# A change to a kernel

A Trainium2 kernel in Tile. Each change is traced through the code before it is run; then its result is given, and at the end why.

## The inputs

From the reference program:

~~~python
D_MODEL = 1024
BATCH = 1
SEQ = 2048
DEPTH = 1
DEC_BATCH = 8
DEC_SEQ = 16
PAST_LEN = 1024
CHUNK = 64
Q_BLOCK = 128
D_MIX = D_MODEL
SB_WIDTH = D_MIX // 2
SB_HEAD_DIM = 64
SB_HEADS = SB_WIDTH // SB_HEAD_DIM
HG_WIDTH = D_MIX - SB_WIDTH
HG_HEAD_DIM = 128
HG_HEADS = HG_WIDTH // HG_HEAD_DIM
SPLIT_WIDTHS = [SB_WIDTH] * 4 + [HG_WIDTH] * 4
D_IN = sum(SPLIT_WIDTHS)
DEEPNORM_ALPHA = (2 * DEPTH) ** 0.25
DEEPNORM_BETA = (8 * DEPTH) ** -0.25
LN_EPS = 1e-5
RMS_EPS = 1e-6
kernel_name = "stickbreak_hgrn2_deepnorm_stream_step"
_first_inputs = setup_inputs
_narrow_inputs = setup_inputs
~~~

The reference program's inputs, by name, type and shape:

~~~text
x_prompt: float32 [1, 2048, 1024]
x_sample: float32 [8, 16, 1024]
cache_k: float32 [1, 8, 8, 1024, 64]
cache_v: float32 [1, 8, 8, 1024, 64]
state_s: float32 [1, 8, 4, 128, 128]
w_in: float32 [1, 1024, 4096]
w_out: float32 [1, 1024, 1024]
lb_logits: float32 [2, 512]
hgrn_norm_g: float32 [1, 512]
ln_g: float32 [1, 1024]
ln_b: float32 [1, 1024]
~~~

## The kernel

This version passes the check below. Parts that the changes do not touch are left out, as marked.

~~~python
from contextlib import ExitStack
import numpy as np
import concourse.bass as bass
import concourse.tile as tile
from concourse import mybir
from concourse._compat import with_exitstack
F32 = mybir.dt.float32
F32R = mybir.dt.float32r
U8 = mybir.dt.uint8
AF = mybir.ActivationFunctionType
ALU = mybir.AluOpType
PSUM = bass.MemoryType.PSUM
DRAM = bass.MemoryType.DRAM
P = 128
DM = 1024
KT = DM // P
T = 2048
NB, TS = 8, 16
PAST = 1024
H, DH = 8, 64
HG, DG = 4, 128
ALPHA = 2.0 ** 0.25
LN_EPS = 1e-5
RMS_EPS = 1e-6
LEVELS = (1, 2, 4, 8, 16, 32, 64)
BLK = 32
C0 = -2
W0 = 6
WL = 3
I0 = 2
PRE = 2
NL = LEVELS.index(BLK)
TW = 384
TX = T + P
CW = 512
PASSES = ((0, 8), (8, 12), (12, 16))
NP = H // 2
HRATE = 1.0
SRATE = 0.9
CRATE = 2
ORATE = 0.9
QA, KA, VA, GA, QH, FH, IH, GH = (512 * i for i in range(8))
def constants():
    i = np.arange(P)
    s, t = i[:, None], i[None, :]
    x = s ^ t
    lev = np.stack([(s < t) & (x >= m) & (x < 2 * m) for m in LEVELS[:NL]] + [s == t], 1)
    f = lambda a: np.ascontiguousarray(a, dtype=np.float32)
    c = {
        "ident": f(s == t),
        "ntri": f(np.where(t < s, 0.0, -2.0 ** 66)),
        "levels": f(lev),
        "tri16": f(np.arange(TS)[None, :] < (i % TS)[:, None]),
        "hmask": f((i // TS)[:, None] == np.arange(H)[None, :]),
    }
    return c
@with_exitstack
def stream_step_kernel(ctx: ExitStack, tc: tile.TileContext, x_prompt, x_sample, cache_k, cache_v, state_s,
# ... lines 59 to 62 left out
    ctx.enter_context(tc.manual_schedule())
    mm, act, dve, pool, dma = nc.tensor.matmul, nc.scalar, nc.vector, nc.gpsimd, nc.sync
    ALLOC = lambda name, bufs=1, **k: tc.tile_pool(name=name, bufs=bufs, **({} if "space" in k and k["space"] == DRAM
                                                                             else {"reuse_waits": "tile"}), **k)
    f32 = lambda ap: ap.bitcast(F32)
    cst = ctx.enter_context(ALLOC("cst"))
    scr = ctx.enter_context(ALLOC("scr", space=DRAM))
    ident = cst.tile([P, P], F32, name="ident")
    dma.dma_start(ident, ident_d)
    identr = cst.tile([P, P], F32R, name="identr")
    ntri = cst.tile([P, P], F32R, name="ntri")
    ones = cst.tile([P, P], F32R, name="ones")
    pool.memset(f32(ones), 1.0)
    lev = cst.tile([P, NL + 1, P], U8, name="lev")
    hmask = cst.tile([P, H], F32, name="hmask")
    qT_d = scr.tile([4, P, TX], F32, name="qT_d")
    kT_d = scr.tile([4, P, TX], F32, name="kT_d")
    gT_d = scr.tile([4, P, TX], F32, name="gT_d")
    zn_d = scr.tile([NB * (TS * H * P + TS)], F32, name="zn_d")
    ks_d = scr.tile([P, 512], F32, name="ks_d")
    vs_d = scr.tile([P, 512], F32, name="vs_d")
    v_d = scr.tile([T, 512], F32, name="v_d")
    mx_d = [scr.tile([P, TX], F32, name=f"mx_d{e}") for e in range(KT)]
    nhalf = cst.tile([P, 4], F32, name="nhalf")
    pool.memset(nhalf, -0.5)
    vecs = cst.tile([P, 12], F32, name="vecs")
    lb = cst.tile([P, HG], F32, name="lb")
    oml = cst.tile([P, HG], F32, name="oml")
    ng = vecs[:, 8:12]
    def copy(eng, dst, src):
        if eng is act:
            act.copy(dst, src)
        elif eng is pool:
            pool.tensor_scalar(dst, src, 1.0, None, ALU.mult)
        else:
            eng.tensor_copy(dst, src)
    def split(eng_hi, eng_lo, hi, lo, src):
        copy(eng_hi, hi, src)
        eng_lo.tensor_tensor(lo, src, f32(hi), ALU.subtract)
    late = []
    def defer(fn, n=2):
        late.append([n, fn])
    def tick():
        for d in late:
            d[0] -= 1
        while late and late[0][0] <= 0:
            late.pop(0)[1]()
    def rsqrt(dst, src, scale, eps):
        pool.tensor_scalar(dst, src, scale, eps, ALU.mult, ALU.add)
        pool.tensor_tensor(dst, dst, nhalf[:, :dst.shape[1]], ALU.pow)
    def bc(ap, n):
        return ap.unsqueeze(2).to_broadcast([ap.shape[0], ap.shape[1], n])
    LZ = 3
    LS = 2
    SB = 2 * LZ + 2
    PB = 4
    GO = 1
    jobs = [(p, b0, b1) for b0, b1 in PASSES for p in range(NP)]
    units = []
    first = {}
    for job, (p, b0, b1) in enumerate(jobs):
        first[job] = len(units)
        for qb in range(b0, b1):
            first.setdefault((p, qb // 4), len(units))
            nk = (qb + 1) * P
            for lo in range((nk - 1) // CW * CW, -1, -CW):
                units.append((job, qb, lo, min(lo + CW, nk), lo + CW >= nk, lo == 0))
    NU = len(units)
    NS = 90
    SH0 = pool
    SH1 = dve
    KE = pool
    WE = dve
    SE = dve
    Ks, Vs, Qs, Gs, Os, U = {}, {}, {}, {}, {}, {}
    todo = {}
    later, later2, later3 = [], [], []
    def at(step, fn):
        todo.setdefault(max(step, -LZ - 9), []).append(fn)
    def load_k(job, i):
        p, b0, b1 = jobs[job]
        c = (b1 - 1) // 8 - i
        if c < 0:
            return
        if i == 0:
            Ks[job] = (stk if job else wn).tile([P, T], F32, name="kst", tag="kst" if job else "wh")
        cs = slice(c * 1024, min((c + 1) * 1024, b1 * P))
        dma.dma_start(Ks[job][:, cs], kT_d[p][:, cs])
    def load_v(job, i):
        p, b0, b1 = jobs[job]
        c = (b1 - 1) // 8 - i
        if c < 0:
            return
        if i == 0:
            Vs[job] = stk.tile([P, 16, P], F32, name="vst", tag="vst")
        v0, v1 = c * 8, min((c + 1) * 8, b1)
        dma.dma_start(Vs[job][:, v0:v1], v_d[v0 * P:v1 * P, p * P:(p + 1) * P].rearrange("(b p) c -> p b c", p=P))
    def load_q(p, g):
        if p == g == 0:
            Qs["pre"] = wn.tile([P, 2, 512], F32, name="qr", tag="wl")
        q = Qs["pre"][:, g] if p == 0 and g < 2 else qk.tile([P, 512], F32, name="qr", tag="qr", bufs=3)
        dma.dma_start(q, qT_d[p][:, g * 512:(g + 1) * 512])
        Qs[(p, g)] = q
    hg_ctx, wn_ctx = ExitStack(), ExitStack()
    wn = wn_ctx.enter_context(ALLOC("wn", side="right"))
    with ExitStack() as ph:
        E = lambda *a, **k: ph.enter_context(ALLOC(*a, **k))
        R = lambda *a, **k: hg_ctx.enter_context(ALLOC(*a, side="right", **k))
# ... lines 171 to 177 left out
        st = [[stp.tile([P, P], F32, name=f"st{h}_{j}") for j in range(3)] for h in range(HG)]
        pp = E("pp", 2, space=PSUM)
        pt = R("pt", 2, space=PSUM)
        psc = R("psc", 2, space=PSUM)
        pho = R("pho", 2, space=PSUM)
        x_s = x_sample.rearrange("b t d -> (b t) d")
        TILES = {0: [(0, 384), (384, 384), (768, 384)], 1: [(0, 384), (384, 384), (768, 256)]}
        def tok0(half, t):
            return T if half == 0 and t >= 1024 else half * 1024 + t
        def spans(half, t0, n):
            if half == 0 and t0 + n > 1024:
                return [(0, t0, 1024 - t0), (1024 - t0, T, t0 + n - 1024)]
            return [(0, half * 1024 + t0, n)]
        A = [(KA, 0), (QA, 0), (VA, 0), (GA, 0), (VA, 2), (KA, 1), (QA, 1), (GA, 1),
             (KA, 2), (QA, 2), (GA, 2), (KA, 3), (QA, 3), (GA, 3)]
        order = []
        for half in range(2):
            a = list(A)
            take = [3, 3, 2, 6]
            for h in range(HG):
                if h % 2 == 0:
                    order.append((half, IH, h))
                order += [(half, sec, h) for sec in (FH, QH, GH)]
                order += [(half, *a.pop(0)) for _ in range(take[h])]
        wide = lambda sec: sec in (VA, IH)
        loads = []
        for i, (half, sec, j) in enumerate(order):
            for c in range(2 if wide(sec) else 1):
                loads.append((i, c))
        raws = {}
        nload = [0]
        def load_raw(upto):
            while nload[0] < len(loads) and nload[0] < upto:
# ... lines 211 to 213 left out
                if wide(sec):
                    r = wp.tile([P, 4, 2 * P], F32, name="wr", tag="wr")
                    dma.dma_start(r, w_in[0][c * 512:(c + 1) * 512, c0:c0 + 2 * P].rearrange("(k p) c -> p k c", p=P))
                else:
                    r = wp.tile([P, KT, P], F32, name="wr", tag="wr")
# ... lines 219 to 225 left out
        def split_w(i):
# ... lines 227 to 230 left out
            hi = (wn if w else wp).tile([P, KT, m * P], F32R, name="wh", tag="wh", bufs=1 if w else 2)
            lo = (wn if w else wp).tile([P, KT, m * P], F32R, name="wl", tag="wl", bufs=1 if w else 2)
            for c in range(m):
                load_raw(first_load[i] + c + 1)
                r = raws.pop((i, c))
                n = 4 // m
                for e in range(2):
                    ks, kr = slice(4 * c + n * e, 4 * c + n * e + n), slice(n * e, n * e + n)
                    split(act, dve if i == 0 and e else pool, hi[:, ks], lo[:, ks], r[:, kr])
            wts[i] = hi, lo
        xT = {}
        xraw = {}
        def load_x(half, b):
            if b >= (9 if half == 0 else 8) or (half, b) in xraw:
                return
            r = xr.tile([P, DM], F32, name=f"x{half}_{b}", tag="x")
            t = tok0(half, b * P)
            dma.dma_start(r, x_s if t == T else x_prompt[0, t:t + P, :])
            xraw[(half, b)] = r
        def prep_x(half, i):
            t0, n = TILES[half][i]
            xh = xt.tile([P, KT, TW], F32R, name="xh", tag=f"xh{i}")
            xl = xt.tile([P, KT, TW], F32R, name="xl", tag=f"xl{i}")
            xT[i] = xh, xl
            for b in range(t0 // P, (t0 + n) // P):
# ... lines 256 to 258 left out
                for k4 in range(2):
                    ps = pt.tile([P, 4, P], F32, name="xT", tag="pt")
# ... lines 261 to 267 left out
        def pe_T(i, o, n, w):
            (wh, wl), (xh, xl) = w, xT[i]
            for k in range(KT):
                mm(o, wh[:, k], xh[:, k, :n], start=k == 0, stop=False)
                mm(o, wh[:, k], xl[:, k, :n], start=False, stop=False)
                mm(o, wl[:, k], xh[:, k, :n], start=False, stop=k == KT - 1)
                if k in (2, 5):
                    yield
        def pe_N(i, o, b, w):
            (wh, wl), (xh, xl) = w, xT[i]
            ts = slice(b * P, (b + 1) * P)
            for k in range(KT):
                mm(o, xh[:, k, ts], wh[:, k], start=k == 0, stop=False)
                mm(o, xh[:, k, ts], wl[:, k], start=False, stop=False)
                mm(o, xl[:, k, ts], wh[:, k], start=False, stop=k == KT - 1)
                if k == 3:
                    yield
        def silu_to(dst, o, n, scalar=None):
            sg = ev.tile([P, TW], F32, name="sg", tag="sg", bufs=1)
            act.activation(sg[:, :n], o, AF.Sigmoid)
            if scalar is None:
                dve.tensor_tensor(dst, o, sg[:, :n], ALU.mult)
            else:
                dve.scalar_tensor_tensor(dst, o, scalar, sg[:, :n], ALU.mult, ALU.mult)
        def evac_T(half, sec, j, i, o, n, hg):
# ... lines 293 to 301 left out
            else:
                e = ev.tile([P, TW], F32, name="ev", tag="ev", bufs=3)
# ... lines 304 to 312 left out
        def k_natural(half, j, t0, n, e):
            nb = n // P
            ps = pt.tile([P, 4, P], F32, name="kn", tag="pt")
            for b in range(nb):
                nc.tensor.transpose(ps[:, b], e[:, b * P:(b + 1) * P], ident)
            kn = ev.tile([P, 3, P], F32, name="kn", tag="kn")
            act.copy(kn[:, :nb], ps[:, :nb])
            defer(lambda: k_store(half, j, t0, n, kn))
        def k_store(half, j, t0, n, kn):
            for a, c, m in spans(half, t0, n):
                b0, bn = a // P, m // P
                if c == T:
                    dma.dma_start(ks_d[:, j * P:(j + 1) * P], kn[:, b0])
                    continue
                for hh in range(2):
                    dma.dma_start(k_prompt[0, 0, 2 * j + hh, c:c + m].rearrange("(b p) d -> p b d", p=P),
                                  kn[:, b0:b0 + bn, hh * DH:(hh + 1) * DH])
        def evac_N(half, sec, j, i, b, o, hg):
            t = TILES[half][i][0] + b * P
            if sec == IH:
                for c in range(2):
                    dve.tensor_copy(hg[c][:, t // P], o[:, c * P:(c + 1) * P])
                return
            vt = ev.tile([P, 256], F32, name="vt", tag="kn")
            act.copy(vt, o)
            defer(lambda: v_store(j, tok0(half, t), vt))
        def v_store(j, r0, vt):
            if r0 == T:
                dma.dma_start(vs_d[:, j * P:j * P + 256], vt)
                return
            dma.dma_start(v_d[r0:r0 + P, j * P:j * P + 256], vt)
            v3 = vt.rearrange("t (h d) -> t h d", d=DH)
            dma.dma_start(v_prompt[0, 0, 2 * j:2 * j + 4, r0:r0 + P].rearrange("h t d -> t h d"), v3)
        def hgrn(half, h, hg, t0, nch):
# ... lines 347 to 353 left out
            if smp:
                s0 = xr.tile([P, NB, P], F32, name="s0", tag="x")
                dma.dma_start(s0, state_s[0, :, h].rearrange("b d e -> d b e"))
            kS = hw.tile([P, TW], F32, name="kS", tag="kS")[:, :n]
            dve.tensor_scalar(kS, f, -1.0, 1.0, ALU.mult, ALU.add)
            sc = hw.tile([P, 3, P], F32, name="sc", tag="sc")
            dp = hw.tile([P, TW], F32, name="dp", tag="kN")[:, :n]
            dh = hw.tile([P, TW], F32R, name="dh", tag="dh")[:, :n]
            dl = hw.tile([P, TW], F32R, name="dl", tag="dl")[:, :n]
# ... lines 363 to 366 left out
            def scores(k):
                ps = psc.tile([P, 4, P], F32, name="ps", tag="ps")
                for c in range(k):
                    mm(ps[:, c], ch(kS, c), ch(q, c), start=True, stop=True)
                return ps[:, :k]
            tot = f
            tot16 = None
            for li, m in enumerate(LEVELS):
# ... lines 375 to 377 left out
                else:
                    ps = psc.tile([P, 4, P], F32, name="ps", tag="ps")
# ... lines 380 to 383 left out
                def keep_scores():
                    if m < BLK:
                        dve.copy_predicated(sc[:, :k], lev[:, li:li + 1].to_broadcast([P, k, P]), ps)
                        return
                    for s0_ in range(0, P, 2 * m):
                        dve.tensor_copy(sc[s0_:s0_ + m, :k, s0_ + m:s0_ + 2 * m], ps[s0_:s0_ + m, :k, :m])
# ... lines 390 to 396 left out
                nt = hw.tile([P, TW // 2 // m], F32, name=f"tot{m}", tag=f"tot{m}")[:, :nn // (2 * m)]
# ... lines 398 to 406 left out
            ps = psc.tile([P, 4, P], F32, name="ps", tag="ps")[:, :nch]
# ... lines 408 to 410 left out
            pk = pt.tile([P, 4, P], F32, name="pk", tag="pt")
            for c in range(nch):
                nc.tensor.transpose(pk[:, c], ch(kS, c), ident)
            kN = hw.tile([P, 3, P], F32, name="kN", tag="kN")
            act.copy(kN[:, :nch], pk[:, :nch])
            if smp:
                qz = xr.tile([P, NB, P], F32, name="qz", tag="x")
# ... lines 418 to 421 left out
            po = pho.tile([P, 4, P], F32, name="po", tag="po")
            pu = pt.tile([P, 4, P], F32, name="pu", tag="pt")
# ... lines 424 to 426 left out
            tmp = hw.tile([P, 2, P], F32, name="stt", tag="stt")
# ... lines 428 to 442 left out
            if smp:
                c = npr
                mm(po[:, c], sc[:, c], iv(c), start=True, stop=False)
                for b in range(NB):
                    mm(po[:, c], qz[:, b], s0[:, b], start=False, stop=b == NB - 1)
            ms = hw.tile([P, 4], F32, name="ms", tag="ms")
            mo = hw.tile([P, 3, P], F32, name="mo", tag="mo")
            for c in range(nch):
                act.activation(mo[:, c], po[:, c], AF.Square, accum_out=ms[:, c:c + 1])
            yield
            rs = hw.tile([P, 4], F32, name="rs", tag="rs")
            rsqrt(rs[:, :nch], ms[:, :nch], 1.0 / DG, RMS_EPS)
            yield
            on = hw.tile([P, 3, P], F32, name="on", tag="on", bufs=1)
            dve.tensor_tensor(on[:, :nch], po[:, :nch], bc(rs[:, :nch], P), ALU.mult)
            yield
            pq = pt.tile([P, 4, P], F32, name="pq", tag="pt")
            for c in range(nch):
                nc.tensor.transpose(pq[:, c], on[:, c], ident)
            dve.tensor_tensor(mo[:, :nch], pq[:, :nch], g.rearrange("p (c t) -> p c t", t=P), ALU.mult)
            mf = mo.rearrange("p c t -> p (c t)")
            for a, c, m in spans(half, t0, n):
                defer(lambda a=a, c=c, m=m: dma.dma_start(mx_d[4 + h][:, c:c + m], mf[:, a:a + m]), 2)
            if half == 1 and t0 + n == 1024:
                dma.dma_start(s_prompt[0, 0, h], st[h][(c0 // 3 + 3 * half + 1) % 3])
            if smp:
# ... lines 469 to 472 left out
                for b in range(NB):
                    if b % 4 == 0:
                        pb = psc.tile([P, 4, P], F32, name="pb", tag="ps")
                        mm(pb, kN[:, npr], iz[:, b:b + 4], start=True, stop=True)
                    o = npr * P // TS + b
                    dve.scalar_tensor_tensor(s0[:, b], s0[:, b], tot16[:, o:o + 1], pb[:, b % 4], ALU.mult, ALU.add)
                defer(lambda: dma.dma_start(s_sample[0, :, h].rearrange("b d e -> d b e"), s0), 2)
        def small():
            levf = xr.tile([P, NB, P], F32, name="levf", tag="x")[:, :NL + 1]
            dma.dma_start(levf, levels_d)
            dma.dma_start(hmask, hmask_d)
            vraw = xr.tile([12, P], F32, name="vraw", tag="x")
            dma.dma_start(vraw[0:8, :], lb_logits.rearrange("r (h p) -> (r h) p", p=P))
            dma.dma_start(vraw[8:12, :], hgrn_norm_g[0].rearrange("(h p) -> h p", p=P))
            nt_raw = xr.tile([P, P], F32, name="nt_raw", tag="x")
# ... lines 488 to 492 left out
            pv = pt.tile([P, 512], F32, name="pv", tag="pt")
            nc.tensor.transpose(pv[:, :12], vraw, ident[:12, :12])
            dve.tensor_copy(vecs, pv[:, :12])
            mx = cst.tile([P, HG], F32, name="lbmx")
            ee = cst.tile([P, 2, HG], F32, name="lbe")
            den = cst.tile([P, HG], F32, name="lbd")
# ... lines 499 to 506 left out
        chains = []
        credit = [0.0]
        def step_chain():
            if not chains:
                return False
            g = chains.pop(0)
            done = next(g[1], 0) == 0
            if not done:
                chains.insert(min(1, len(chains)), g)
            return True
        RATE = HRATE
        prep = []
        def run_prep(n):
            while prep and n:
                if next(prep[0], 0) == 0:
                    prep.pop(0)
                else:
                    n -= 1
        def weave(rate):
            tick()
            run_prep(1)
            credit[0] = min(credit[0] + rate, 2.0)
            while credit[0] >= 1.0 and step_chain():
                credit[0] -= 1.0
        def drain(upto):
            while any(c[0] <= upto for c in chains):
                step_chain()
                tick()
        def gen1(g):
            for _ in g:
                yield 1
# ... lines 538 to 548 left out
        for i, (half, sec, j) in enumerate(order):
            hg = None
            if sec == IH:
                drain(4 * half + j - 2)
                for c in range(2):
                    ihs[j + c] = hp.tile([P, 9, P], F32, name="hi", tag="hi", bufs=3)
                hg = [ihs[j], ihs[j + 1]]
            elif sec in (FH, QH, GH):
                if sec == FH:
                    drain(4 * half + j - 2)
                    hgs[j] = {a: hp.tile([P, 3 * TW], F32, name=f"h{a}", tag=f"h{a}") for a in "qfg"}
                    hgs[j]["i"] = ihs[j]
                hg = hgs[j]
            w = wts.pop(i)
            last = i + 1 < len(order) and order[i + 1][0] != half
            if i == len(order) - 1:
                load_k(0, 0)
# ... lines 566 to 571 left out
            for ti, (t0, n) in enumerate(TILES[half]):
                if wide(sec):
                    for b in range(n // P):
                        ps = pp.tile([P, 512], F32, name="pj", tag="pj")
# ... lines 576 to 580 left out
                else:
                    ps = pp.tile([P, 512], F32, name="pj", tag="pj")
                    o = ps[:, :n]
                    for _ in pe_T(ti, o, n, w):
                        weave(RATE)
                    if i == 1 and ti == 0:
                        next(consts, None)
                    for a in pend:
                        k_natural(*a)
                    pend = []
                    kn = evac_T(half, sec, j, ti, o, n, hg)
                    if kn:
                        pend.append(kn)
                    weave(RATE)
                if ti == (i == 0):
                    split_w(i + 1)
                elif ti == 1 and i + 2 < len(order):
                    load_raw(first_load[i + 2] + 2)
                if last:
                    prep.append(gen1(prep_x(1, ti)))
            if i == 0:
                next(consts)
            if sec == GH:
                for t0, n in TILES[half]:
                    chains.append((4 * half + j, gen1(hgrn(half, j, hg, t0, n // P))))
        for a in pend:
            k_natural(*a)
        for _ in range(4):
            tick()
    with ExitStack() as ph:
        E = lambda *a, **k: ph.enter_context(ALLOC(*a, **k))
        stk = E("stk", 2)
        qk = E("qk", 2)
        row = E("row", 2)
        fix = E("fix")
        wtp = E("wtp", 4)
        pz = E("pz", 2, space=PSUM)
        one = []
        smp_ctx = ExitStack()
        skr = smp_ctx.enter_context(ALLOC("skr"))
        tri16 = fix.tile([P, TS], F32, name="tri16")
        dma.dma_start(tri16, tri16_d)
        NK = 4
        keeps = [fix.tile([P, CW + 1], F32, name=f"keep{i}") for i in range(NK)]
        for t in keeps:
            pool.memset(t[:, CW:CW + 1], 1.0)
        SC = DH ** -0.5
        cnt = [0]
        def new_keep(ks):
            cnt[0] += 1
            return ks[cnt[0] % len(ks)]
        def scan(kp, wd, carry, pr):
            kr = kp[:, CW - wd:CW + 1][:, ::-1]
            by = one[0].to_broadcast([P, wd + 1]) if one else kr
            dve.tensor_tensor_scan(pr[:, CW - wd:CW + 1][:, ::-1], kr, by, carry, ALU.mult, ALU.bypass)
        def load_g(p, g):
            gt = qk.tile([P, 512], F32, name="gt", tag="gt", bufs=3)
            dma.dma_start(gt, gT_d[p][:, g * 512:(g + 1) * 512])
            Gs[(p, g)] = gt
        for job, (p, b0, b1) in enumerate(jobs):
            n0 = first[job] - LZ
            for i in range(2):
                if job:
                    at(n0 - 5 + 2 * i, lambda j=job, i=i: load_k(j, i))
                at(n0 + i if job else -99, lambda j=job, i=i: load_v(j, i))
            for g in range(b0 // 4, b1 // 4):
                n1 = first[(p, g)] - LZ
                if job:
                    at(n1 - 4, lambda p=p, g=g: load_q(p, g))
                at(n1 + GO if job else -99, lambda p=p, g=g: load_g(p, g))
        def z_part(u):
            if u >= NU or u < 0:
                return
            job, qb, lo, hi, top, bot = units[u]
            wd = hi - lo
            q, k = Qs[(jobs[job][0], qb // 4)], Ks[job]
            q0 = qb % 4 * P
            zs = [pz.tile([P, CW], F32, name="z", tag="pz") for _ in range(2)]
            if top:
                for z in zs:
                    mm(z[:, wd - P:wd], identr, ntri, start=True, stop=False, skip_group_check=True)
            for a, z in enumerate(zs):
                r = slice(a * DH, (a + 1) * DH)
                mm(z[:, :wd], q[r, q0:q0 + P], k[r, lo:hi], start=not top, stop=True, skip_group_check=True)
            for a, z in enumerate(zs):
                s = row.tile([P, CW], F32, name="s", tag="s", bufs=SB)
                act.activation(s[:, :wd], z[:, :wd], AF.Sigmoid, scale=SC)
                kp = new_keep(keeps)
                if a == 0 or u >= NS:
                    act.activation(kp[:, CW - wd:CW], z[:, :wd], AF.Sigmoid, scale=-SC)
                else:
                    later.append(lambda kp=kp, s=s: KE.tensor_scalar(kp[:, CW - wd:CW], s[:, :wd], -1.0, 1.0,
                                                                     ALU.mult, ALU.add))
                U[(u, a)] = [s, kp]
        def s_part(u, a):
            if u >= NU or u < 0:
                return
            job, qb, lo, hi, top, bot = units[u]
            wd = hi - lo
            s, kp = U[(u, a)]
            pr = row.tile([P, CW + 1], F32, name="pr", tag="pr", bufs=PB)
            scan(kp, wd, 1.0 if top else U[(u - 1, a)][1], pr)
            pool.tensor_tensor(s[:, :wd], s[:, :wd], pr[:, CW - wd + 1:CW + 1], ALU.mult)
            U[(u, a)] = [s, pr[:, CW - wd:CW - wd + 1]]
        WT = {}
        def t_part(u, a):
            if u < 0:
                return
            job, qb, lo, hi, top, bot = units[u]
            nw = hi - lo
            pt_ = pw.tile([P, 512], F32, name="wt", tag="pw")
            th = wtp.tile([P, 512], F32, name="wh", tag="wh")
            for x in range(0, nw, P):
                nc.tensor.transpose(pt_[:, x:x + P], U[(u, a)][0][:, x:x + P], ident)
            copy(act, th[:, :nw], pt_[:, :nw])
            WT[(u, a)] = th
        def c_part(u):
            if u < 0 or u >= NU:
                return
            job, qb, lo, hi, top, bot = units[u]
            p = jobs[job][0]
            if top:
                Os[p] = pa.tile([P, 512], F32, name="po", tag="po")
            o, v, n = Os[p], Vs[job], (hi - lo) // P
            th = [WT.pop((u, a)) for a in range(2)]
            for x in range(n):
                for a in range(2):
                    r = slice(a * DH, (a + 1) * DH)
                    mm(o[r, :P], v[:, lo // P + x, r], th[a][:, x * P:(x + 1) * P],
                       start=top and x == 0, stop=bot and x == n - 1)
            if bot:
                finish(p, qb)
        mos = {}
        def finish(p, qb):
            po, gt, e = Os.pop(p), Gs[(p, qb // 4)], qb % 2
            if e == 0:
                mos[p] = qk.tile([P, 2, P], F32, name="mo", tag="mo", bufs=3)
            mo = mos[p]
            later.append(lambda: dve.tensor_tensor(mo[:, e], po[:, :P], gt[:, qb % 4 * P:(qb % 4 + 1) * P], ALU.mult))
            def store():
                dma.dma_start(mx_d[p][:, (qb - 1) * P:(qb + 1) * P], mo)
                done.add((p, qb // 2))
            if e:
                defer(store, 4)
        def sample_init():
            dma.dma_start(qs, qT_d[:, :, T:].rearrange("a p t -> p a t"))
            dma.dma_start(ks, kT_d[:, :, T:].rearrange("a p t -> p a t"))
            yield
            load_ks(0, 1)
            dma.dma_start(vs, vs_d)
            dma.dma_start(gs, gT_d[:, :, T:].rearrange("a p t -> p a t"))
            for t in qbd:
                pool.memset(t, 0.0)
            for _ in range(I0):
                yield
            for g in range(2):
                zn = px.tile([P, 4, P], F32, name="zn", tag="px")
                for i in range(4):
                    a = slice(g * DH, g * DH + DH)
                    mm(zn[:, i], qs[a, i], ks[a, i], start=True, stop=True)
                s = sk.tile([P, CW], F32, name="ss", tag="ss", bufs=2)
                act.activation(s.rearrange("p (h t) -> p h t", t=P), zn, AF.Sigmoid, scale=SC)
# ... lines 743 to 745 left out
            for h in range(H):
                o = (h % 2 * 4 + h // 2) * P
                dma.dma_start(snc[h * TS:(h + 1) * TS], zv[:, :, o:o + TS].rearrange("b t s -> t b s"))
            later.append(lambda: pool.tensor_tensor(snc, snc, tri16.unsqueeze(1).to_broadcast([P, NB, TS]), ALU.mult))
        kraws, vraws = {}, {}
        def load_ks(b, c):
            if b >= NB:
                return
            t = skr.tile([P, 4, H, DH], F32, name="kr", tag="kr", bufs=2)
            dma.dma_start(t, cache_k[0, b, :, c * CW:(c + 1) * CW].rearrange("h (p j) d -> p j h d", j=4))
            kraws[(b, c)] = t
        def load_vs(b, c, jh):
            t = sk.tile([P, H, 2, DH], F32, name="vr", tag="vr", bufs=4)
            dma.dma_start(t, cache_v[0, b, :, c * CW:(c + 1) * CW].rearrange(
                "h (p j) d -> p h j d", j=4)[:, :, 2 * jh:2 * jh + 2])
            vraws[(b, c, jh)] = t
        rows = {}
        def sample_k(b, c):
            qb = qbd[b % 2]
            cs = slice(b * TS, (b + 1) * TS)
            if c == 1:
                for a, eng in ((0, act), (1, dve)):
                    copy(eng, qb[a * DH:(a + 1) * DH, :, a * TS:(a + 1) * TS], qs[a * DH:(a + 1) * DH, :, cs])
                sn = sk.tile([P, P], F32, name="sn", tag="sn")
                pool.memset(sn, 0.0)
                pool.tensor_copy(sn[:, cs], snc[:, b])
                rows[b] = sn
            load_ks(*((b, 0) if c == 1 else (b + 1, 1)))
            kr = kraws.pop((b, c))
            ks_ = []
            for p in range(4):
                pk = px.tile([P, 4, P], F32, name="pk", tag="px")
                for j in range(4):
                    nc.tensor.transpose(pk[:, j], kr[:, j, 2 * p:2 * p + 2].rearrange("p h d -> p (h d)"), ident)
                kt = sk.tile([P, 4, P], F32, name="kt", tag="kt", bufs=4)
                act.copy(kt, pk)
                ks_.append(kt)
                yield
            yield
            zs = px.tile([P, 4, P], F32, name="zs", tag="px")
            for p in range(4):
                mm(zs[32 * p:32 * p + 32], qb[:, p], ks_[p], start=True, stop=True)
            yield
            s = sk.tile([P, CW], F32, name="ss", tag="ss", bufs=2)
# ... lines 790 to 794 left out
        def row_keep(s, wd, name):
            kp = skeeps[name]
            SE.tensor_scalar(kp[:, CW - wd:CW], s, -1.0, 1.0, ALU.mult, ALU.add)
            return kp
        def row_scan(kp, wd, carry):
            pr = sk.tile([P, CW + 1], F32, name="spr", tag="spr", bufs=2)
            scan(kp, wd, carry, pr)
            return pr
        def w_t(w, nj, tag, bufs):
            pt_ = px.tile([P, 4, P], F32, name="swt", tag="px")
            for j in range(nj):
                nc.tensor.transpose(pt_[:, j], w[:, j], ident)
            wt_ = sk.tile([P, nj, P], F32, name=tag, tag=tag, bufs=bufs)
            copy(act, wt_, pt_[:, :nj])
            return wt_
        so = {}
        def sample_r(b, c):
            s = rows.pop((b, c))
            kp = row_keep(s, CW, 0)
            if c == 1:
                sn = rows.pop(b)
                kn = row_keep(sn, P, 1)
            yield
            yield
            if c == 1:
                pn = row_scan(kn, P, 1.0)
                rows["carry"] = pn[:, CW - P:CW - P + 1]
                wn = sk.tile([P, 1, P], F32, name="swn", tag="swn")
# ... lines 823 to 828 left out
            w = sk.tile([P, 4, P], F32, name="sw", tag="sw", bufs=2)
# ... lines 830 to 833 left out
        def sample_v(b, c):
            w = rows.pop("w")
            if c == 1:
                rows["tn"] = w_t(rows.pop("n"), 1, "swN", 1)
            yield
            rows[("t", c)] = w_t(w, 4, "swT", 3)
            yield
            yield
            if c == 1:
                return
            tn, t1, t0 = rows.pop("tn"), rows.pop(("t", 1)), rows.pop(("t", 0))
            blocks = [(tn[:, 0], lambda p: vs[:, p * P:(p + 1) * P])]
            for cc, t in ((1, t1), (0, t0)):
                for j in range(4):
                    v = vraws.pop((b, cc, j // 2)) if j % 2 else vraws[(b, cc, j // 2)]
                    blocks.append((t[:, j], lambda p, v=v, j=j: v[:, 2 * p:2 * p + 2, j % 2]))
            o = so[b] = px.tile([P, P], F32, name="so", tag="px")
            for n, (t, v) in enumerate(blocks):
                for p in range(4):
                    r = slice(32 * p, 32 * p + 32)
                    mm(o[r], t[:, r], v(p), start=n == 0, stop=n == len(blocks) - 1)
                if n in (2, 4, 6):
                    if b + 1 < NB:
# ... lines 857 to 861 left out
        def sample_o(b):
            om = sk.tile([P, P], F32, name="om", tag="om")
            act.copy(om, so.pop(b))
            yield
            yield
            pse = px.tile([P, 4, 2, TS], F32, name="pse", tag="px")
            nc.tensor.transpose(pse.rearrange("q p a t -> q (p a t)"), om, ident)
            def gate():
                for a in range(2):
                    r = slice(a * DH, (a + 1) * DH)
                    dve.tensor_tensor(ms_[r, :, b * TS:(b + 1) * TS], pse[r, :, a],
                                      gs[r, :, b * TS:(b + 1) * TS], ALU.mult)
            later.append(gate)
            yield
        def all_samples():
# ... lines 877 to 882 left out
            for n in range(len(seq) + 3):
                live = []
                if n >= 3 and seq[n - 3][1] == 0:
                    live.append(sample_o(seq[n - 3][0]))
                for lag, stage in ((2, sample_v), (1, sample_r), (0, sample_k)):
                    if 0 <= n - lag < len(seq):
                        live.append(stage(*seq[n - lag]))
                while live:
                    live = [g for g in live if next(g, 0) is None]
                    yield
            for p in range(4):
                dma.dma_start(mx_d[p][:, T:], ms_[:, p])
        done = set()
        credit = [0.0]
        def run_later():
            now = later[:]
            later[:], later2[:], later3[:] = later2[:], later3[:], []
            for fn in now:
                fn()
        def run_steps(n0, n1, guest, rate):
            for n in range(n0, n1):
                for fn in todo.pop(n, []):
                    fn()
                for i in range(2):
                    run_later()
                    s_part(n + LS, i)
                    if 0 <= n < NU:
                        t_part(n, i)
                    if i == 1:
                        z_part(n + LZ)
                        c_part(n - 1)
                    tick()
                    if n >= -LZ:
                        credit[0] += rate
                    while credit[0] >= 1:
                        next(guest, None)
                        credit[0] -= 1
        def last_chains():
            while step_chain():
                yield
        run_steps(-LZ - 9, 0, last_chains(), CRATE)
        while step_chain():
            tick()
        for _ in range(4):
            tick()
        hg_ctx.close()
        pw = E("pw", 2, space=PSUM)
        px = E("px", 2, space=PSUM)
        pa = E("pa", 1, space=PSUM)
        one.append(E("pone", 1, space=PSUM).tile([P, 1], F32, name="one"))
        dve.memset(one[0], 1.0)
        sk = smp_ctx.enter_context(ALLOC("sk"))
        gs = sk.tile([P, 4, P], F32, name="gs")
        ks = sk.tile([P, 4, P], F32, name="ks")
        vs = sk.tile([P, 512], F32, name="vs")
        snc = sk.tile([P, NB, TS], F32, name="snc")
        ms_ = sk.tile([P, 4, P], F32, name="ms_")
        skeeps = [sk.tile([P, CW + 1], F32, name="skp0"), sk.tile([P, CW + 1], F32, name="skp1")]
        for t in skeeps:
            pool.memset(t[:, CW:], 1.0)
        qs = sk.tile([P, 4, P], F32, name="qs")
        qbd = [sk.tile([P, 4, 32], F32, name=f"qbd{i}") for i in range(2)]
        at(first[1], wn_ctx.close)
        def new_rows(h):
            for src, dst in ((ks_d, k_sample), (vs_d, v_sample)):
                dma.dma_start(dst[0, :, h], src[:, h * DH:(h + 1) * DH].rearrange("(b t) d -> b t d", t=TS))
        for h in range(H):
            at(NS + 4 * h, lambda h=h: new_rows(h))
        guest = all_samples()
        credit[0] = C0
        run_steps(0, NS, guest, SRATE)
        for _ in guest:
            run_later()
        smp_ctx.close()
# ... lines 957 to 960 left out
        woh = wo.tile([P, KT, DM], F32R, name="woh")
        wol = wo.tile([P, KT, DM], F32R, name="wol")
        lng = wo.tile([P, DM], F32, name="lng")
        lnb = wo.tile([P, DM], F32, name="lnb")
        xs_f = x_sample.rearrange("b t d -> (b t) d")
        ysf = y_sample.rearrange("b t d -> (b t) d")
        L = {}
        BLKS = [16] + list(range(16))
        def ready(k):
            return BLKS[k] == 16 or all((p, BLKS[k] // 2) in done for p in range(NP))
        def out_load(k):
            if k >= len(BLKS) or k in L or not ready(k):
                return
            blk = BLKS[k]
            ms = []
            for hf in range(2):
                m = pools[0].tile([P, 4, P], F32, name="mt", tag=f"mt{hf}")
                for e in range(4):
                    dma.dma_start(m[:, e], mx_d[4 * hf + e][:, blk * P:(blk + 1) * P])
                ms.append(m)
            L[k] = {"m": ms}
        def out_x(k):
            if k not in L or "x" in L[k]:
                return
            blk = BLKS[k]
            x = pools[1].tile([P, DM], F32, name="xr", tag="xr", bufs=3)
            dma.dma_start(x, xs_f if blk == 16 else x_prompt[0, blk * P:(blk + 1) * P, :])
            L[k]["x"] = x
        def out_split(k, hf):
            if k not in L or hf in L[k]:
                return
            mh = pools[0].tile([P, 4, P], F32R, name="mh", tag=f"mh{hf}")
            ml = pools[0].tile([P, 4, P], F32R, name="ml", tag=f"ml{hf}")
            split(act, pool, mh, ml, L[k]["m"][hf])
            L[k][hf] = mh, ml
        def out_mm(k, ps, e, cs):
            mh, ml = (t[:, e % 4] for t in L[k][e // 4])
            mm(ps, mh, woh[:, e, cs], start=e == 0, stop=False)
            mm(ps, mh, wol[:, e, cs], start=False, stop=False)
            mm(ps, ml, woh[:, e, cs], start=False, stop=e == KT - 1)
        def add(k, bs, c, cs, ps):
            x = L[k]["x"]
            if k == len(BLKS) - 1:
                add_x(x, bs, c, cs, ps)
            else:
                later.append(lambda: add_x(x, bs, c, cs, ps))
        def out_first():
            raw = {}
            def load(e):
                if e < KT:
                    raw[e] = io.tile([P, DM], F32, name="wor", tag="xr", bufs=3)
                    dma.dma_start(raw[e], w_out[0, e * P:(e + 1) * P, :])
# ... lines 1013 to 1017 left out
            bs = io.tile([P, 2, 6], F32, name="bs", tag="bs")
            ps = [px.tile([P, 512], F32, name="py", tag="px") for _ in range(2)]
            for i in range(2 * KT + WL):
                e, c = divmod(i, 2)
                if e < KT:
# ... lines 1023 to 1027 left out
                    copy(act, h, r)
                    later.append(lambda eng=eng, h=h, l=l, r=r: eng.tensor_tensor(l, r, f32(h), ALU.subtract))
                if i in (0, 2):
                    out_split(0, i // 2)
# ... lines 1032 to 1044 left out
        def out_proj():
            yield from out_first()
            for k, blk in list(enumerate(BLKS))[1:]:
                while k not in L:
                    out_load(k)
                    yield
                    yield
                for hf in range(2):
                    if hf not in L[k]:
                        out_split(k, hf)
                        yield
                out_load(k + 1)
                while tails:
                    run_tail()
                    yield
                out_x(k)
                x = L[k]["x"]
                bs = io.tile([P, 2, 6], F32, name="bs", tag="bs")
                for c in range(2):
                    cs = slice(c * 512, (c + 1) * 512)
                    ps = px.tile([P, 512], F32, name="py", tag="px")
                    for e in range(KT):
                        out_mm(k, ps, e, cs)
                        if e % 2 == 1:
                            if c == 1 and e % 4 == 3:
                                out_split(k + 1, e // 4)
                            run_tail()
                            out_load(k + 1)
                            out_x(k + 1)
                            yield
                    add(k, bs, c, cs, ps)
                tails.extend(norm(blk, x, bs))
            while tails:
                run_tail()
                yield
        tails = []
        def run_tail():
            if tails:
                tails.pop(0)()
        def add_x(x, bs, c, cs, ps):
            dve.scalar_tensor_tensor(x[:, cs], x[:, cs], ALPHA, ps, ALU.mult, ALU.add)
            dve.bn_stats(bs[:, c], x[:, cs])
        def norm(blk, x, bs):
            mv = io.tile([P, 2], F32, name="mv", tag="mv")
            rd = io.tile([P, 1], F32, name="rd", tag="rd")
            def stats():
                dve.bn_aggr(mv, bs)
                rsqrt(rd, mv[:, 1:2], 1.0, LN_EPS)
            def center(cs, eng):
                if eng is dve:
                    dve.scalar_tensor_tensor(x[:, cs], x[:, cs], mv[:, 0:1], lng[:, cs], ALU.subtract, ALU.mult)
                else:
                    dve.tensor_scalar(x[:, cs], x[:, cs], mv[:, 0:1], rd, ALU.subtract, ALU.mult)
                    pool.tensor_tensor(x[:, cs], x[:, cs], lng[:, cs], ALU.mult)
            def shift(cs, eng):
                if eng is dve:
                    dve.scalar_tensor_tensor(x[:, cs], x[:, cs], rd, lnb[:, cs], ALU.mult, ALU.add)
                else:
                    pool.tensor_tensor(x[:, cs], x[:, cs], lnb[:, cs], ALU.add)
            def store(cs):
                dma.dma_start(ysf[:, cs] if blk == 16 else y_prompt[0, blk * P:(blk + 1) * P, cs], x[:, cs])
            h0, h1 = slice(0, 512), slice(512, DM)
            if blk == BLKS[-1]:
                return [stats] + [f for h in (h0, h1) for f in (lambda h=h: center(h, dve), lambda h=h: shift(h, dve),
                                                                lambda h=h: store(h))]
            def both():
                shift(h0, SH0)
                shift(h1, SH1)
            skip = lambda: None
            return [skip, stats, skip, skip, lambda: center(h0, SH0), lambda: center(h1, SH1), both,
                    lambda: store(slice(0, DM))]
        guest = out_proj()
        run_steps(NS, NU + 1, guest, ORATE)
        run_later()
        run_later()
        run_later()
        for _ in range(4):
            tick()
        for _ in guest:
            run_later()
_INS = ["x_prompt", "x_sample", "cache_k", "cache_v", "state_s", "w_in", "w_out", "lb_logits", "hgrn_norm_g",
        "ln_g", "ln_b"]
_OUTS = [(1, T, DM), (NB, TS, DM), (1, 1, H, T, DH), (1, 1, H, T, DH), (1, 1, HG, DG, DG),
         (1, NB, H, TS, DH), (1, NB, H, TS, DH), (1, NB, HG, DG, DG)]
def kernel(**inputs):
    import concourse.bacc as bacc
    from concourse.bass_utils import run_bass_kernel_spmd
    nc = bacc.Bacc("TRN2", target_bir_lowering=False, num_devices=1)
    arrays, args = {}, []
    for name, a in [(n, np.ascontiguousarray(inputs[n])) for n in _INS] + list(constants().items()):
        arrays[f"in_{name}"] = a
        args.append(nc.dram_tensor(f"in_{name}", a.shape, mybir.dt.from_np(a.dtype), kind="ExternalInput").ap())
    for i, shape in enumerate(_OUTS):
        args.append(nc.dram_tensor(f"out_{i}", shape, F32, kind="ExternalOutput").ap())
# ... lines 1139 to 1143 left out
~~~

## The check

Each version is built for the chip and then run in the instruction-level simulator with its race detector on. The run must end, and the outputs must be finite and agree with the reference within bounds. A version can fail by a data race, a semaphore race, a deadlock, NaN or inf, wrong values, a read of memory that it has not written, or a refusal by the build. The simulator fills memory that was never written with NaN and refuses most reads of bytes that still belong to an earlier tile. Tile gives a tile its slot at its first write; tiles of one tag take their slots in the order in which the code first writes them, while other ready work may be reordered; a deadlock over slots is found when the kernel is built.

## Change 1, to the kernel above

~~~diff
--- before.py
+++ after.py
@@ -129,6 +129,7 @@
                 units.append((job, qb, lo, min(lo + CW, nk), lo + CW >= nk, lo == 0))
     NU = len(units)
     NS = 90
+    CB = 2
     SH0 = pool
     SH1 = dve
     KE = pool
@@ -613,7 +614,7 @@
         qk = E("qk", 2)
         row = E("row", 2)
         fix = E("fix")
-        wtp = E("wtp", 4)
+        wtp = E("wtp", 8)
         pz = E("pz", 2, space=PSUM)
         one = []
         smp_ctx = ExitStack()
@@ -700,23 +701,26 @@
             job, qb, lo, hi, top, bot = units[u]
             p = jobs[job][0]
             if top:
-                Os[p] = pa.tile([P, 512], F32, name="po", tag="po")
-            o, v, n = Os[p], Vs[job], (hi - lo) // P
-            th = [WT.pop((u, a)) for a in range(2)]
+                slot[0] += 1
+            o, v, n = po[:, slot[0] % 4], Vs[job], (hi - lo) // P
+            th = [WT.pop((u, a), None) for a in range(2)]
+            if th[0] is None:
+                return
             for x in range(n):
                 for a in range(2):
                     r = slice(a * DH, (a + 1) * DH)
-                    mm(o[r, :P], v[:, lo // P + x, r], th[a][:, x * P:(x + 1) * P],
-                       start=top and x == 0, stop=bot and x == n - 1)
+                    mm(o[r], v[:, lo // P + x, r], th[a][:, x * P:(x + 1) * P],
+                       start=top and x == 0, stop=bot and x == n - 1, skip_group_check=True)
             if bot:
-                finish(p, qb)
+                finish(p, qb, o)
         mos = {}
-        def finish(p, qb):
-            po, gt, e = Os.pop(p), Gs[(p, qb // 4)], qb % 2
+        slot = [0]
+        def finish(p, qb, o):
+            gt, e = Gs[(p, qb // 4)], qb % 2
             if e == 0:
                 mos[p] = qk.tile([P, 2, P], F32, name="mo", tag="mo", bufs=3)
             mo = mos[p]
-            later.append(lambda: dve.tensor_tensor(mo[:, e], po[:, :P], gt[:, qb % 4 * P:(qb % 4 + 1) * P], ALU.mult))
+            later.append(lambda: dve.tensor_tensor(mo[:, e], o, gt[:, qb % 4 * P:(qb % 4 + 1) * P], ALU.mult))
             def store():
                 dma.dma_start(mx_d[p][:, (qb - 1) * P:(qb + 1) * P], mo)
                 done.add((p, qb // 2))
@@ -910,11 +914,13 @@
                         t_part(n, i)
                     if i == 1:
                         z_part(n + LZ)
-                        c_part(n - 1)
+                        if n % CB == 0 or n >= NU:
+                            for c in range(n - CB, n):
+                                c_part(c)
                     tick()
                     if n >= -LZ:
                         credit[0] += rate
-                    while credit[0] >= 1:
+                    while credit[0] >= 1 and (i or n < NS):
                         next(guest, None)
                         credit[0] -= 1
         def last_chains():
@@ -928,7 +934,7 @@
         hg_ctx.close()
         pw = E("pw", 2, space=PSUM)
         px = E("px", 2, space=PSUM)
-        pa = E("pa", 1, space=PSUM)
+        po = E("pa", 1, space=PSUM).tile([P, 4, P], F32, name="po")
         one.append(E("pone", 1, space=PSUM).tile([P, 1], F32, name="one"))
         dve.memset(one[0], 1.0)
         sk = smp_ctx.enter_context(ALLOC("sk"))
~~~

### Trace

1. The hunks in order.
 - `CB = 2`, a new constant.
 - Pool `wtp` goes from 4 to 8 bufs of tag `wh` ([P,512] F32, 2048 bytes each).
 - `c_part` loses the per-block `pa.tile`. It uses `po[:, slot[0] % 4]`, pops `WT` with a default, and adds `skip_group_check=True`.
 - `finish` takes `o`, and `slot` is a new list.
 - `run_steps` calls `c_part` in pairs on even `n` or at `n >= NU`.
 - The guest loop gains `(i or n < NS)`.
 - `po` becomes one [P,4,P] F32 PSUM tile, 2048 bytes, one bank.

2. `NU` and the pairing. A `qb` has `qb // 4 + 1` units, so the passes hold 12, 12 and 16 per `p`: 40 x 4 = 160. At n=0 the calls are c=-2,-1, which return. At n=2 they are 0,1; at n=90, 88,89; at n=160, 158,159. No unit is skipped or repeated, so the early return after the `slot` increment never happens. For n below 0, `u < 0` returns before `po`, still unassigned, is touched. `slot` is bound before the first `run_steps`. Coverage is complete.

3. `th` slots. At an even n, `t_part(n, 0)` and `t_part(n, 1)` precede `c_part`, so units n-2, n-1 and n hold 6 tiles. The readers of n-2 and n-1 are then emitted. Eight slots cover this without a slot cycle.

4. Space. `wtp` grows by 8192 bytes. The last phase, as far as printed:
 - `cst` about 3136;
 - `stk` 32768;
 - `qk` 15360;
 - `row` 16384 + 8320;
 - `fix` about 8384;
 - `wtp` 16384;
 - `wo` 73728;
 - `xr` 12288.

 That makes 186752. The `mt`, `mh` and `ml` tags add 12288 per buf: 199040 with one buf, 211328 with two, plus a few hundred bytes for small tiles. The Trainium skill's SBUF page puts usable space at about 208 KiB, 212992 bytes. The buf counts are in left-out lines, as are some pools alive before `hg_ctx.close()`, so no refusal can be shown. The PSUM count stays 2+2+2+1+1 = 8.

5. One bank for four blocks: can a `start` destroy an open sum? The Trainium skill's PSUM page says the flag clears bits, not data, in the bank on the quadrants written. Head 0 writes partitions 0-63 and head 1 writes 64-127, so their quadrants are separate. Units run in sequence, so a block's `bot` precedes the next `top`; only one group is open per quadrant. Finished slots keep their data.

6. Does DVE read a slot while PE writes another slot of that bank? The accesses are to one tile, and Tile orders two engines' accesses to the same bank within a tensor. The multiply is emitted at the next `run_later`, before the next pair of `c_part` calls, while slot reuse is four blocks away. A wait is generated in each direction, so no collision arises.

7. `Gs`, `Vs` and `mos` with later consumers. `load_g` goes out at `first - 2` with 3 bufs, and a group lasts at least 4 units, so a one-step delay of the reader does not reach the reuse three groups on. `store` is deferred 4 ticks, after the multiply. At n=160 the in-loop tick and four more release it. These places hold.

8. The guest condition. Below NS nothing changes. For n from 90, each n adds 0.9 twice, and calls happen only at i=1. Formerly a rate of 0.9 gave at most one call per half-step, with `run_later()` before each. Now 1.8 credit per n gives a pattern of 1,2,2,2,2 calls, and the two calls in one `while` have no `run_later` between them. Which guest code relies on that separation?

9. `out_proj` defers work: `later.append(lambda: add_x(x, bs, c, cs, ps))`. `add_x` holds `dve.bn_stats(bs[:, c], x[:, cs])`. After the c=1 `add` come `tails.extend(norm(blk, x, bs))` and, without a yield, the next k. If k+1 is loaded and split, which `out_load(k + 1)` and `out_split(k + 1, e // 4)` arranged earlier, this reaches `while tails: run_tail(); yield`. Call A therefore appends `add_x` for c=1, runs `skip` and yields. Call B runs `stats`: `dve.bn_aggr(mv, bs)`. One `skip` is the whole margin, and it was enough when a `run_later` lay between A and B.

10. Do A and B fall in one pair? The steady period is 8 yields in the two c loops plus 8 in `tails`, 16 calls. The call pattern has period 9: `1 | 2 3 | 4 5 | 6 7 | 8 9`. A pairs with B when A is at position 2, 4, 6 or 8. Successive A positions move by 16 mod 9 = 7, giving r, r+7, r+5, r+3, r+1, r+8: six distinct residues. Only five positions are harmless, so six transitions must include a bad one. From n=90 to 160 about 127 calls are made. `out_first` takes roughly 20 or so (partly left out), leaving about 106, or about six periods.

11. Are those blocks ready? Blocks 0-7 belong to units 0-47, finished long before n=90, so k=1..8 load promptly and the 16-call period holds. A few calls more or fewer in `out_first` shift r; even with three or four transitions a miss needs a lucky alignment.

12. The effect. When A and B pair, `bn_aggr` is emitted reading all of `bs`, while only `bs[:, 0]` has a writer. The c=1 `bn_stats` is emitted at the next i=0. Dependencies follow emission order, so the later write merely waits for the read. The bytes of `bs[:, 1]` then hold an earlier tile's data in that slot, or nothing written. `add_x` for c=0 was several calls earlier and is safe.

13. Other guests under pairing: the deferred subtract in `out_first` has a lag of `WL = 3` calls before use, which always spans a `run_later`. The `px` chunks are four calls apart, so their readers precede reuse.

14. Weighing: the PSUM packing and `c_part` batching hold. The fault met first is `bn_aggr` ahead of the second `bn_stats`, fixed by emission order rather than timing. The forecast is a refused read of bytes the current `bs` tile has not written; wrong values are the alternative if the stale bytes pass.

Verdict before the run: it reads memory that it has not written, or goes out of bounds (chance of passing: 13 in 100).

### Result

The version read memory that it had not written, or went out of bounds.

~~~text
RuntimeError: Attempt to read data for sbuf tensor bs_17958 (id: 2247) accessed memory that's potentially conflicting with
  - bs_17145 (line 1068, id: 2120)
~~~

## Trying a fix

Steps 9 to 12 found it: `bs_17958` (id 2247) is read by `bn_aggr` before its second `bn_stats`, over bytes of the earlier `bs_17145` (line 1068, id 2120). A repair can put `stats` two calls after `skip`'s predecessor, beyond any pair; moving one `skip` ahead does so.

~~~diff
--- before.py
+++ after.py
@@ -1118,5 +1118,5 @@
                 shift(h1, SH1)
             skip = lambda: None
-            return [skip, stats, skip, skip, lambda: center(h0, SH0), lambda: center(h1, SH1), both,
+            return [skip, skip, stats, skip, lambda: center(h0, SH0), lambda: center(h1, SH1), both,
                     lambda: store(slice(0, DM))]
         guest = out_proj()
~~~

Credit below 1 plus 1.8 allows at most two guest calls without a `run_later()`. `stats` now runs two calls after the one that appends `add_x`, so both `bn_stats` are emitted first. The final block calls `add_x` directly. The tail keeps eight entries, so calls, slots and space stay as built, and `center` still follows `stats`. The risk is a later fault that the stopped run had not reached, perhaps in the packed PSUM slots; it looks small. Chance of passing: 90 in 100.

The patched version passed the check.

The pass confirms that two calls between queuing the last `add_x` and `stats` suffice in the simulator; the patched version was not run on a chip. It cures the fault and keeps the paired calls. One `skip` between `stats` and `center` is given up. "two calls after `skip`'s predecessor" is wrong: the count starts at the call that queues `add_x` for c=1, which runs the first `skip` itself.

## Why change 1 failed

The rule comes from the code: a reader must be emitted after its writer, because Tile derives dependencies from emission order. Before the change each half-step at the rate of 0.9 made at most one guest call, after its `run_later()`, so one `skip` was margin enough.

A chip would be harmed: the failing code emits the aggregate first, so stale statistics would normalise the rows.

The trace in hindsight. Steps 8 to 12 decided it: paired calls, a margin of one `skip`, and six distinct positions against five harmless ones.

One figure is off. Step 4 says "`cst` about 3136"; the printed tiles, padded to 32 bytes as its other entries are, give 3104, so "186752" becomes 186720, and "199040" and "211328" fall by 32 as well. Nothing rests on it.

Steps 10 and 13 lean on left-out lines of `out_first`: "roughly 20 or so" calls, and one call per `WL` step. Step 4's open total rested on unseen buf counts.

The first result settles the alignment doubt of step 11, and shows that build and space did not stop this version first. The offered alternative of wrong values did not arise first. The pass of the patched version, which keeps the PSUM packing and the `c_part` pairs, bears out step 14 on both.

To carry over. When a change groups generator calls that used to be separated by a flush of deferred work, count the flushes left between queuing a writer and emitting its reader, over every alignment of the call pattern.
